# A change to a kernel

A Trainium2 kernel in raw Bass. Each change is traced through the code before it is run; then its result is given, and at the end why.

## The inputs

From the reference program:

~~~python
D_MODEL = 1024
BATCH = 1
SEQ = 256
DEPTH = 2
N_HEADS = 8
N_KV_HEADS = 2
HEAD_DIM = 64
GQA_GROUP = N_HEADS // N_KV_HEADS
ATTN_WIDTH = N_HEADS * HEAD_DIM
KV_WIDTH = N_KV_HEADS * HEAD_DIM
WINDOW = 128
BLOCK = 128
ROPE_THETA = 500000.0
ROT_DIM = HEAD_DIM // 4
POOL_SIZES = (2, 4, 8, 16)
POOL_WIDTH = D_MODEL // 2
POOL_GROUP = POOL_WIDTH // len(POOL_SIZES)
N_BRANCHES = 2
IN_WIDTH = ATTN_WIDTH + 2 * KV_WIDTH + POOL_WIDTH + N_BRANCHES * D_MODEL
D_FF = 2816
EPS = 1e-6
SSD_D_INNER = D_MODEL
SSD_HEADDIM = 64
SSD_HEADS = SSD_D_INNER // SSD_HEADDIM
SSD_GROUPS = 2
SSD_HPG = SSD_HEADS // SSD_GROUPS
SSD_STATE = 128
SSD_CONV = 4
SSD_CHUNK = 128
SSD_CONV_DIM = SSD_D_INNER + 2 * SSD_GROUPS * SSD_STATE
RET_HEADS = 4
RET_QK_DIM = 128
RET_HEAD_V = D_MODEL // RET_HEADS
RET_CHUNK = 128
ROPE_BASE = 10000.0
ATT_Q_HEADS = 16
ATT_KV_HEADS = 2
ATT_GROUP = ATT_Q_HEADS // ATT_KV_HEADS
ATT_HEAD_DIM = D_MODEL // ATT_Q_HEADS
ATT_BLOCK = 128
REL_BUCKETS = 32
def setup_inputs(seed=0):
    out = dict(first_inputs(seed))
    for name, value in second_inputs(seed + 1).items():
        if name != "x":
            out[name + "_2"] = value
    return out
def setup_inputs(seed=0):
    import zlib
    import numpy as np
    out = dict(_drawn_inputs(seed))
    spreads = {}
    factors = {'b_gate': 5.766, 'attn_sink': 8.0, 'attn_sinks_2': 6.973}
    for name, (base, spread) in spreads.items():
        noise = np.random.default_rng([zlib.crc32(name.encode()), seed]).standard_normal(out[name].shape)
        drawn = base * np.exp(spread * noise) if base else spread * noise
        out[name] = __import__('jax').numpy.asarray(drawn.astype(out[name].dtype))
    for name, factor in factors.items():
        out[name] = (out[name] * factor).astype(out[name].dtype)
    return out
~~~

## The kernel

This version passes the check below. Parts that the changes do not touch are left out, as marked.

~~~python
from contextlib import ExitStack
import numpy as np
import concourse.bass as bass
from concourse import mybir
ALU = mybir.AluOpType
ACT = mybir.ActivationFunctionType
AX = mybir.AxisListType
F32 = mybir.dt.float32
F32R = mybir.dt.float32r
ds = bass.ds
P = 128
EPS = 1e-6
SLOTS = 4
RAWS = 5
UNIT = 2048
NARROW = 256
PIECES = 8
class Table:
    def __init__(self, n, rounds):
        self.n, self.at, self.total = n, {}, [0] * n
        for uses in rounds:
            k = 0
            for name, places in uses:
                if isinstance(places, int):
                    places = [(k + i) % n for i in range(places)]
                for i, place in enumerate(places):
                    self.total[place] += 1
                    self.at[name, i] = (place, self.total[place])
                k = places[-1] + 1
    def use(self, name, i=0):
        return self.at[name, i]
MIXER_UNITS = (21, 56)
# ... lines 33 to 39 stand in the diff
SPLITS = (
    [("mixp", 2), ("turn_y", 4)],
    [("turn_r", 4), ("turn_s", 4), ("turn_y", 4)],
)
CHUNKS = (
    [("q", (0,)), ("kv", (1,)), ("p", (0,)), ("gate", (1, 0, 1)), ("pv0", (0,)), ("gate_b", (1,)), ("br_p", (1, 1)),
     ("br_a", (0, 1))],
    [("rqk", (0, 1)), ("akv", (0,)), ("aq", (1, 0)), ("rv", (1, 0)), ("rg", (1, 0)), ("gate_r", (1, 0)), ("pv0", (1,)),
     ("br_r", (0, 1)), ("gate_a0", (0,)), ("pv1", (1,)), ("gate_a1", (0,)), ("xbc", (1, 0, 1)), ("br_a", (0, 1)),
     ("z", (0, 1)), ("gate_s", (0, 0)), ("ys", (1, 1)), ("br_s", (1, 0))],
)
KV = 272
HEADS = (0, 3, 6, 9, 12, 14, 16)
def tables(depth):
    def every(of):
        return [[((b, l, name), n) for name, n in of[b]] for b in range(2) for l in range(depth)]
    norms = []
    for b in range(2):
        for l in range(depth):
            for name in ("f1", "m", "f2"):
                norms.append(((b, l, "pre_" + name), 2))
                if b and name == "m":
                    norms.append(((b, l, "s"), 1))
                if b:
                    norms.append(((b, l, "post_" + name), 2))
        if not b:
            norms.append(((b, depth - 1, "final"), 2))
    chunks = Table(2, every(CHUNKS))
    last = {}
    for b in range(2):
        for l in range(depth):
            ends = [chunks.use((b, l, name), c) for name in (("br_s",) if b else ("br_a",)) for c in range(2)]
            last[b, l] = {pair: (pair, 2 * n) for pair, n in ends}
    return dict(
        last=last,
        work=Table(4, every(WORK)),
        split=Table(1, every(SPLITS)),
        chunks=chunks,
        norms=Table(1, [norms]),
        squares=Table(1, [[u for u in norms if not u[0][2].startswith("post_")]]),
        means=Table(1, [[u for u in norms if not u[0][2].startswith("pre_")]]),
    )
def build(nc, a):
    depth, dm, d_ff = a["ffn1_w1"].shape
    kd = dm // P
    half = dm // 2
# ... lines 86 to 102 left out
    with ExitStack() as ctx:
        def sb(name, shape, dt=F32):
            return ctx.enter_context(nc.sbuf_tensor(name, shape, dt))
        def sem(name):
            return ctx.enter_context(nc.semaphore(name))
# ... lines 108 to 115 left out
        after = nc.alloc_sbuf_tensor_at("after", [P, 16, 2, P], F32, offset=nc.sbuf_base - 2 * kd * 2 * P * 4)
        ident = sb("ident", [P, P])
        field = sb("field", [P, 14400])
# ... lines 119 to 142 left out
        decay = blk[:, 0:1024].rearrange("p (h q) -> p h q", h=4)
        rope2 = blk[:, 1024:1536].rearrange("p (r s n) -> p r s n", r=2, s=2)
        rel_bias = blk[:, 1536:5632].rearrange("p (h k) -> p h k", h=16)
        work = [ctx.enter_context(nc.psum_tensor(f"work{i}", [P, 512], F32)) for i in range(4)]
# ... lines 147 to 153 left out
        A = dict(
            gate=[view(0, 2, dm), view(2048, 2, dm)],
            qk=view(4096, 2, 640), v=view(5888, 2, P),
            p=view(6144, 2, 512),
            qT=view(7168, 8, 2 * P), e=lambda g, r, hp: view(9216 + 512 * (4 * r + hp), 2, 2 * P), pooled=view(13312, 4, 2 * P),
# ... lines 159 to 162 left out
        R = dict(qk=view(2048, 2, dm), v=view(4096, 2, dm), g=view(6144, 2, dm), qT=view(8192, 8, 2 * P),
# ... lines 164 to 172 left out
        B = dict(q=view(11776, 2, dm), oT=view(11776, 4, 2 * P), k=view(13824, 2, P), v=view(14080, 2, P),
                 kk=view(2048, 2, 2, P), kT=view(3072, 2, 2 * P), qT=view(8192, 8, 2 * P), gate=view(9728, 2, dm), e=places)
# ... lines 175 to 191 left out
        sink_e = sm[:, 48:64].rearrange("p (r h) -> p r h", r=2)
        inv = sm[:, 64:80].rearrange("p (r h) -> p r h", r=2)
        raw_loaded = [sem(f"raw_loaded{s}") for s in range(RAWS)]
        hi_split = [sem(f"hi_split{s}") for s in range(SLOTS)]
        unit_split = [sem(f"unit_split{s}") for s in range(SLOTS)]
        unit_used = [sem(f"unit_used{s}") for s in range(SLOTS)]
        work_filled = [sem(f"work_filled{i}") for i in range(4)]
        work_read = [sem(f"work_read{i}") for i in range(4)]
        first_loaded = sem("first_loaded")
        first_hi = sem("first_hi")
        first_split = sem("first_split")
        heat_set = sem("heat_set")
        hi_turned = sem("hi_turned")
        consts_loaded = sem("consts_loaded")
        ident_loaded = sem("ident_loaded")
        x_loaded = [sem(f"x_loaded{r}") for r in range(2)]
        vec_loaded = sem("vec_loaded")
        gain1_loaded = sem("gain1_loaded")
        post_loaded = sem("post_loaded")
        blk_loaded = sem("blk_loaded")
        bias_loaded = [sem(f"bias_loaded{i}") for i in range(2)]
        chunk_read = [sem(f"chunk_read{i}") for i in range(2)]
        exponents_bounded = sem("exponents_bounded")
        dve_step = sem("dve_step")
        rows_ready = sem("rows_ready")
        tops_ready = sem("tops_ready")
        probs_ready = sem("probs_ready")
        totals_added = sem("totals_added")
        inv_ready = sem("inv_ready")
        probs_scaled = sem("probs_scaled")
        qk_turned = sem("qk_turned")
        probs_turned_low = sem("probs_turned_low")
        pv_done = sem("pv_done")
        out_hi = sem("out_hi")
        out_split = sem("out_split")
        gate_ready = sem("gate_ready")
        mixed_ready = sem("mixed_ready")
        table_ready = sem("table_ready")
        scratch_stored = sem("scratch_stored")
# ... lines 231 to 236 stand in the diff
        padded_ready = sem("padded_ready")
        conv_ready = sem("conv_ready")
        xc_ready = sem("xc_ready")
        sums_ready = sem("sums_ready")
        sums_stored = sem("sums_stored")
        sums_loaded = [sem(f"sums_loaded{i}") for i in range(4)]
        after_ready = sem("after_ready")
        decay_ready = sem("decay_ready")
        factors_ready = sem("factors_ready")
        scaled_ready = sem("scaled_ready")
        seg_ready = sem("seg_ready")
        y_done = sem("y_done")
        y_ready = sem("y_ready")
        h_ready = sem("h_ready")
        h_added = sem("h_added")
        half_summed = sem("half_summed")
        out_squared = sem("out_squared")
        h_turned = sem("h_turned")
        xt_hi_ready = sem("xt_hi_ready")
        xt_ready = sem("xt_ready")
        eps_added = sem("eps_added")
        squared = sem("squared")
        mean_ready = sem("mean_ready")
        rs_ready = sem("rs_ready")
        silu_ready = sem("silu_ready")
        hidden_ready = sem("hidden_ready")
        hidden_blocks = sem("hidden_blocks")
        hidden_turned = sem("hidden_turned")
        hidden_hi = sem("hidden_hi")
        hidden_split = sem("hidden_split")
        post_scaled = sem("post_scaled")
        exponent_set = sem("exponent_set")
        stored = sem("stored")
        def count(kind, block, l, name, i=0):
            return T[kind].use((block, l, name), i)
        def unit_count(pos):
            return pos % SLOTS, pos // SLOTS + 1
        def width(pos):
            return short.get(pos, UNIT)
# ... lines 276 to 309 left out
        def events(block, l, per, k):
            return l * per[block] + (per[0] * depth if block else 0) + k
        PASSES, ROWS, GATES = (1, 2), (0, 2), (8, 12)
        def key_tiles(block, r):
            return 2 if not block or r else 1
        def gain(name):
            return {"f1": 0, "m": 8, "f2": 16, "s": 24, "ret": 32}[name]
        block_ = ctx.enter_context(nc.Block())
        @block_.sync
        def _(sp):
            def load(pos, parts):
# ... lines 321 to 324 left out
                for dst, src in parts(raw[:, at, :]):
                    sp.dma_start(dst, src).then_inc(raw_loaded[at], 16)
# ... lines 327 to 329 left out
            def gate_up(block, name, l, j, k0):
                wg, wu, off, _ = w_f[block, name]
                def parts(dst):
                    d = dst.rearrange("p (t s n) -> p t s n", t=4, s=2)
# ... lines 334 to 336 left out
            def down(block, name, l, j):
                wd = a[w_f[block, name][3]].rearrange("l (t p) n -> l t p n", p=P)
                def parts(dst):
                    d = dst.rearrange("p (t n) -> p t n", t=2)
                    return tuple((d[:, t, :], wd[l, j * 2 + t, :, :]) for t in range(2))
                return parts
            def small(block, l, name):
# ... lines 344 to 348 left out
                if block:
                    src = {"f1": "ffn1_post_g_2", "f2": "ffn2_post_g_2", "m": "mix_post_g_2"}[name]
                    sp.dma_start(post[:, :], a[src][ds(l, 1), :].partition_broadcast(P)).then_inc(post_loaded, 16)
# ... lines 352 to 357 left out
            def mixer_small(block, l):
                if not block:
                    for dst, src in ((band, "band"), (window, "window")):
                        sp.dma_start(dst, a[src]).then_inc(blk_loaded, 16)
# ... lines 362 to 367 left out
            def ffn(block, name, l, between=lambda j: None):
# ... lines 369 to 371 left out
                else:
                    for t in (0, 2):
                        for dst, src in gate_up(block, name, l, 0, 0)(raw[:, 0, :]):
                            sp.dma_start(dst[:, t:t + 2, :], src[:, t:t + 2, :]) \
# ... lines 376 to 387 left out
            def whole(name, l, k0, c0, cols=512, kts=4):
                def parts(dst):
                    d = dst[:, 0:kts * cols].rearrange("p (t n) -> p t n", t=kts)
# ... lines 391 to 408 left out
            def mixer2(l):
# ... lines 410 to 415 left out
                def branch(i, between=lambda: None):
                    w = a["w_branch_2"].rearrange("l m (t p) n -> l m p t n", p=P)
                    for c in range(2):
                        for k in (0, 4):
                            def parts(dst, c=c, k=k):
                                d = dst.rearrange("p (t n) -> p t n", t=4)
# ... lines 422 to 428 left out
                for k in (0, 4):
                    def parts(dst, k=k):
                        d = dst[:, 0:4 * KV].rearrange("p (t n) -> p t n", t=4)
# ... lines 432 to 463 left out
            def second_block(j):
                if j == 1:
                    for dst, src in ((decay, a["decay"]), (rope2, a["rope2"])):
                        sp.dma_start(dst, src).then_inc(blk_loaded, 16)
# ... lines 468 to 479 left out
            for r in range(2):
                for c in range(2):
                    sp.wait_ge(h_ready, h_count(len(stages), r, c))
                    sp.dma_start(a["out"][0, r * P:(r + 1) * P, c * half:(c + 1) * half],
                                 h[:, r, c * half:(c + 1) * half]).then_inc(stored, 16)
            sp.wait_ge(stored, 64)
        @block_.gpsimd
        def _(pool):
# ... lines 488 to 490 left out
            def power(dst, src, n):
                nc.gpsimd.tensor_tensor(dst, src, minus_half[:, 0:1], ALU.pow).then_inc(rs_ready, 1)
# ... lines 493 to 502 left out
            def inverse(block, l, g, r):
                n = events(block, l, [2 * n for n in PASSES], 2 * g + r + 1)
# ... lines 505 to 540 left out
        def _(pe):
# ... lines 542 to 549 left out
            def transposes(bank, src, c):
                for t in range(2):
                    for r in range(2):
                        last = nc.tensor.transpose(work[bank][:, (2 * t + r) * P:(2 * t + r + 1) * P],
                                                   src[:, r, c + t * P:c + (t + 1) * P], ident[:, :])
                return last
            def turn(block, l, name, src, pairs, wait):
                for i in pairs:
# ... lines 558 to 560 left out
                    transposes(bank, src, 2 * i * P).then_inc(work_filled[bank], 1)
            def turned(block, l, name, i):
                bank, n = count("work", block, l, name, i)
                pe.wait_ge(work_read[bank], n + 1)
# ... lines 565 to 596 left out
            def ffn(block, name, l):
# ... lines 598 to 619 left out
                def down_part(pos, r, c, k0, first=False, end=False):
                    slot, n = unit_count(pos)
                    for t in range(2):
                        last = product(yt_hi, yt_lo, k0 + t, r, pos, t * dm + c * half, half,
# ... lines 624 to 670 left out
            def part(block, l, name, i, q, pos, r, x, kts=4, cols=512, units=2, turn_name=None):
# ... lines 672 to 676 left out
                for t in range(kts):
                    kt = kts * q + t
                    if turn_name and r == 0 and kt % 2 == 0:
                        turned(block, l, turn_name, kt // 2)
# ... lines 681 to 687 left out
            def project_out(block, l, pos):
                def rows(c, q, r, turn_name=None):
# ... lines 690 to 695 left out
                    for t in range(4):
                        kt = 4 * q + t
                        if turn_name and kt % 2 == 0:
                            turned(block, l, turn_name, kt // 2)
# ... lines 700 to 711 left out
            def fill(block, l, name, i=0):
                bank, n = count("work", block, l, name, i)
                pe.wait_ge(work_read[bank], n)
                return work[bank], work_filled[bank]
# ... lines 716 to 729 left out
            def probs_turned(block, l, g, r, e):
                nk = key_tiles(block, r)
                for hp in range(4):
                    bank, filled = fill(block, l, f"probsT{g}{r}", hp)
                    pe.wait_ge(probs_scaled, events(block, l, [8 * n for n in PASSES], 8 * g + 4 * r + hp + 1))
# ... lines 735 to 739 left out
            def values(block, l, g, r, e, v, kv):
# ... lines 741 to 745 left out
                for i in range(0, 4, 2):
                    for s in range(2):
                        if block or r:
                            turned(block, l, f"probsT{g}{r}", i + s)
# ... lines 750 to 758 left out
            def turn_mixed(block, l, c):
                turn(block, l, "turn_y", mixed2 if block else A["gate"][0], (2 * c, 2 * c + 1), lambda i: pe.wait_ge(
                    mixed_ready, events(block, l, (4, 4), 2 * c + 2)))
            def mixer1(l):
# ... lines 763 to 769 left out
                def both(name, i, q):
                    for r in range(2):
                        rows(name, i, q, r)
# ... lines 773 to 775 left out
                both("gate", 0, 0)
                pe.wait_ge(blk_loaded, events(0, l, (48, 48), 48))
# ... lines 778 to 789 left out
                for i in range(2):
                    bank, filled = fill(0, l, "mixp", i)
                    turned(0, l, "pool", i)
# ... lines 793 to 797 left out
                both("gate", 1, 0)
                pe.wait_ge(qk_turned, l + 1)
                scores(0, l, 0, 0, lambda hp: A["qT"][:, hp, :], lambda hp: A["qT"][:, 4 + hp // 2, :])
                both("gate", 1, 1)
                scores(0, l, 0, 1, lambda hp: A["qT"][:, hp, :], lambda hp: A["qT"][:, 4 + hp // 2, :])
                both("gate", 2, 0)
                both("gate", 2, 1)
                both("gate_b", 0, 0)
                both("gate_b", 0, 1)
                probs_turned(0, l, 0, 1, A["e"])
                turned(0, l, "mixp", 0)
                turned(0, l, "mixp", 1)
                both("br_p", 0, 0)
                values(0, l, 0, 1, A["e"], A["v"], lambda hp: hp // 2)
                rows("br_p", 1, 0, 0)
                values(0, l, 0, 0, A["e"], A["v"], lambda hp: hp // 2)
                rows("br_p", 1, 0, 1)
                pair, n = chunk_count(0, l, "pv0")
                pe.wait_ge(chunk_read[pair], n)
                both("br_a", 0, 0)
                rows("br_a", 1, 0, 0)
                turn_mixed(0, l, 0)
                rows("br_a", 1, 0, 1)
                project_out(0, l, m + 17)
            def mixer2(l):
                m = first_unit[1, l, "m"]
                xt, yt = (xt_hi, xt_lo), (yt_hi, yt_lo)
                def chunk(name, c, first, x=xt, turn_name=None, **kw):
                    project(1, l, name, c, (m + first, m + first + 1), x, turn_name=turn_name, **kw)
                def transposed(name, src, tiles, k0=0):
                    for i in range(tiles // 2):
                        bank, n = count("work", 1, l, name, k0 + i)
                        pe.wait_ge(work_read[bank], n)
                        transposes(bank, src, 2 * i * P).then_inc(work_filled[bank], 1)
                def half(name, c, q, first, r, x=xt, turn_name=None):
                    part(1, l, name, c, q, m + first + q, r, x, turn_name=turn_name)
                def both(name, c, q, first, x=xt, turn_name=None):
                    for r in range(2):
                        half(name, c, q, first, r, x, turn_name)
                pair, _ = count("chunks", 1, l, "rqk")
                first_chunk(number[1, l, "m"], m, lambda r: acc[2 * pair + r][:, :])
                chunk("rqk", 1, 2)
# ... lines 840 to 857 stand in the diff
                transposed("qkT", B["q"], 8)
                both("rv", 1, 0, 12)
                pe.wait_ge(rows_ready, events(1, l, ROWS, 2))
                transposed("qkT", B["kk"].rearrange("p r g n -> p r (g n)"), 2, 4)
                both("rv", 1, 1, 12)
                for i in range(5):
                    turned(1, l, "qkT", i)
                def attend(g, r):
                    scores(1, l, g, r, lambda hp: B["qT"][:, 4 * g + hp, :], lambda hp: B["kT"][:, g, :])
                def turn_probs(g, r):
                    probs_turned(1, l, g, r, B["e"])
                def gather(g, r):
                    values(1, l, g, r, B["e"], B["v"], lambda hp: g)
                attend(0, 0)
                chunk("rg", 0, 14)
                for c in range(2):
                    pair, n = chunk_count(1, l, "rv", c)
                    pe.wait_ge(chunk_read[pair], n)
                for i in range(4):
                    r, hp = divmod(i, 2)
                    bank, filled = fill(1, l, "ret", i)
                    for s in range(2):
                        hd = 2 * hp + s
                        turned(1, l, "decay", hd)
                        v = slice(hd * 256, hd * 256 + 256)
                        last = nc.tensor.matmul(bank[:, s * 256:(s + 1) * 256], R["w"][:, hd, r * P:(r + 1) * P],
                                                R["v"][:, 0, v], start=True, stop=not r)
                        if r:
                            last = nc.tensor.matmul(bank[:, s * 256:(s + 1) * 256], R["w"][:, hd, 2 * P:3 * P],
                                                    R["v"][:, 1, v], start=False, stop=True)
                    last.then_inc(filled, 1)
                chunk("rg", 1, 16)
                turn_probs(0, 0)
                both("gate_r", 0, 0, 18)
                attend(0, 1)
                both("gate_r", 0, 1, 18)
                both("gate_r", 1, 0, 20)
                gather(0, 0)
                turn(1, l, "turn_r", R["g"], range(4), lambda i: pe.wait_ge(ret_ready, l + 1))
                both("gate_r", 1, 1, 20)
                turn_probs(0, 1)
                both("br_r", 0, 0, 22, yt, "turn_r")
                gather(0, 1)
                attend(1, 0)
                both("br_r", 0, 1, 22, yt, "turn_r")
                both("br_r", 1, 0, 24, yt)
                attend(1, 1)
                both("br_r", 1, 1, 24, yt)
                both("gate_a0", 0, 0, 26)
                turn_probs(1, 0)
                both("gate_a0", 0, 1, 26)
                gather(1, 0)
                turn_probs(1, 1)
                both("gate_a1", 0, 0, 28)
                gather(1, 1)
                both("gate_a1", 0, 1, 28)
# ... lines 914 to 923 left out
                def turn_xbc(pairs):
                    for i in pairs:
                        bank, n = count("work", 1, l, "xbcT", i)
                        pe.wait_ge(work_read[bank], n)
                        transposes(bank, S["rows"], 2 * i * P).then_inc(work_filled[bank], 1)
                pe.wait_ge(out_split, l + 1)
                both("br_a", 0, 0, 36, yt)
# ... lines 931 to 935 left out
                both("br_a", 0, 1, 36, yt)
# ... lines 937 to 948 left out
                both("z", 1, 0, 42)
                turn_xs(1)
                both("z", 1, 1, 42)
# ... lines 952 to 977 left out
                half("gate_s", 0, 0, 44, 0)
                half("gate_s", 0, 0, 44, 1)
                carried()
                heads(range(0, 3))
                half("gate_s", 0, 1, 44, 0)
                heads(range(3, 6))
                half("gate_s", 0, 1, 44, 1)
                heads(range(6, 8))
                half("gate_s", 1, 0, 46, 0)
                heads(range(8, 11))
                half("gate_s", 1, 0, 46, 1)
                heads(range(11, 16))
                half("gate_s", 1, 1, 46, 0)
                turn(1, l, "turn_s", S["y"], range(4), lambda i: pe.wait_ge(y_ready, 2 * l + (1 + i // 2)))
                half("gate_s", 1, 1, 46, 1)
                chunk("br_s", 0, 48, yt, "turn_s")
                both("br_s", 1, 0, 50, yt)
                turn_mixed(1, l, 0)
                both("br_s", 1, 1, 50, yt)
# ... lines 997 to 1003 left out
        def _(act):
# ... lines 1005 to 1020 left out
            def turn_hi(block, l, name, pairs, dst, k0, scale):
                for i in pairs:
                    bank, n = count("work", block, l, name, i)
                    act.wait_ge(work_filled[bank], n)
                    for t in range(2):
                        s = vec[:, scale[2 * i + t]:scale[2 * i + t] + 1] if isinstance(scale, list) else scale
                        last = nc.scalar.activation(dst[:, k0 + 2 * i + t, :], work[bank][:, t * 256:(t + 1) * 256],
                                                    ACT.Copy, scale=s)
                    last.then_inc(hi_turned, 1)
            def squares(src, k, to):
                for r in range(2):
                    last = nc.scalar.activation(to[:, r * dm:(r + 1) * dm], src[:, r, :], ACT.Square,
# ... lines 1033 to 1037 left out
            def square_out(stage, pos, r):
                slot, n = used_count(pos, r)
                summed, m = half_count(stage, r)
                for c in range(2):
# ... lines 1042 to 1046 left out
                    nc.scalar.activation(junk[:, i * half:(i + 1) * half], acc[i][:, :], ACT.Square,
                                         scale=dm ** -0.5, accum_out=sq[:, i:i + 1]).then_inc(out_squared, 1)
            def square_added(r):
                for c in range(2):
                    act.wait_ge(h_added, 2 * r + c + 1)
                    i = 2 * r + c
                    last = nc.scalar.activation(junk[:, i * half:(i + 1) * half], h[:, r, c * half:(c + 1) * half],
# ... lines 1054 to 1165 left out
            def take(block, l, name, i, pos, parts, func=ACT.Copy):
                pair, _ = count("chunks", block, l, name, i)
                for r in range(2):
                    slot, n = used_count(pos, r)
                    act.wait_ge(unit_used[slot], n)
                    for cols, dst in parts:
                        last = nc.scalar.activation(dst(r), acc[2 * pair + r][:, cols], func, scale=rs[:, r:r + 1])
                    last.then_inc(chunk_read[pair], 1)
            def copy_bank(block, l, name, i, dst):
                bank, n = count("work", block, l, name, i)
                act.wait_ge(work_filled[bank], n)
                nc.scalar.copy(dst, work[bank][:, :].rearrange("p (t n) -> p t n", t=2)).then_inc(work_read[bank], 1)
# ... lines 1178 to 1182 left out
            def softmax(block, l, g, r, e):
                cols = P * key_tiles(block, r)
                act.wait_ge(tops_ready, events(block, l, [2 * n for n in PASSES], 2 * g + r + 1))
# ... lines 1186 to 1192 left out
            def scale_probs(block, l, g, r, e):
                act.wait_ge(inv_ready, events(block, l, [2 * n for n in PASSES], 2 * g + r + 1))
# ... lines 1195 to 1199 left out
            def values_high(block, l, g):
                pair, _ = count("chunks", block, l, f"pv{g}")
                for c in range(2):
                    act.wait_ge(pv_done, events(block, l, [4 * n for n in PASSES], 4 * g + 2 + c + 1))
                    nc.scalar.copy(yt_hi[:, 4 + 2 * c:6 + 2 * c, :], acc[2 * pair + c][:, :].rearrange("p (t n) -> p t n", t=2)) \
                        .then_inc(out_hi, 1)
            def copy_probs(block, l, g, r, e):
                n = 2 * P * key_tiles(block, r)
                for hp in range(4):
                    bank, m = count("work", block, l, f"probsT{g}{r}", hp)
                    act.wait_ge(work_filled[bank], m)
                    nc.scalar.copy(e(g, r, hp).rearrange("p s n -> p (s n)"), work[bank][:, 0:n]).then_inc(work_read[bank], 1)
            def mixer1(l):
# ... lines 1213 to 1220 left out
                take(0, l, "q", 0, m + 1, [(slice(0, 512), lambda r: A["qk"][:, r, 0:512])])
                through(5)
                take(0, l, "kv", 0, m + 2, [(slice(0, P), lambda r: A["qk"][:, r, 512:640]),
# ... lines 1224 to 1227 left out
                for i in range(2):
                    copy_bank(0, l, "pool", i, A["pooled"][:, 2 * i:2 * i + 2, :])
# ... lines 1230 to 1235 left out
                through(12)
                scale_probs(0, l, 0, 0, A["e"])
                gate(0, l, "gate", 1, A["gate"][0][:, :, 512:1024], 1)
                softmax(0, l, 0, 1, A["e"])
                through(13)
                scale_probs(0, l, 0, 1, A["e"])
                gate(0, l, "gate", 2, A["gate"][1][:, :, 0:512], 2)
                through(15)
                copy_probs(0, l, 0, 1, A["e"])
                through(16)
                gate(0, l, "gate_b", 0, A["gate"][1][:, :, 512:1024], 3)
                values_high(0, l, 0)
                through(19)
                turn_hi(0, l, "turn_y", range(2), yt_hi, 0, 0.5)
                through(20)
                turn_hi(0, l, "turn_y", range(2, 4), yt_hi, 0, 0.5)
                through(22)
                enter(number[0, l, "f2"], "add")
            def mixer2(l):
                m = first_unit[1, l, "m"]
                at = [m + 4]
                def ahead(n):
                    for _ in range(n):
                        split(at[0])
                        at[0] += 1
                def through(u):
                    ahead(m + u + 1 - at[0])
                def rows(name, c, last, dst, func=ACT.Copy):
                    take(1, l, name, c, m + last, [(slice(0, 512), lambda r: dst[:, r, c * 512:(c + 1) * 512])], func)
                ahead(1)
                act.wait_ge(rs_ready, norm_count(1, l, "pre_m", 1))
                rows("rqk", 0, 1, R["qk"])
                through(5)
                rows("rqk", 1, 3, R["qk"])
                through(6)
                take(1, l, "akv", 0, m + 5, [(slice(0, P), lambda r: B["k"][:, r, :]),
                                             (slice(P, 2 * P), lambda r: B["v"][:, r, :]),
                                             (slice(2 * P, KV), lambda r: dt_x[:, r, :])])
                through(8)
# ... lines 1275 to 1282 stand in the diff
                    copy_bank(1, l, "qkT", i, B["qT"][:, 2 * i:2 * i + 2, :])
                through(14)
                copy_bank(1, l, "qkT", 4, B["kT"])
                through(15)
                rows("rv", 1, 13, R["v"])
                through(16)
                softmax(1, l, 0, 0, B["e"])
                act.wait_ge(dt_abs_ready, l + 1)
                nc.scalar.activation(dt_e[:, :, :], dt_abs[:, :, :], ACT.Exp, scale=-1.0)
                nc.scalar.activation(a_exp, row[:, 16:32], ACT.Exp).then_inc(dt_exp_ready, 1)
                through(17)
                scale_probs(1, l, 0, 0, B["e"])
                rows("rg", 0, 15, R["g"], ACT.Silu)
                through(19)
                rows("rg", 1, 17, R["g"], ACT.Silu)
                copy_probs(1, l, 0, 0, B["e"])
                through(21)
                softmax(1, l, 0, 1, B["e"])
                through(22)
                gate(1, l, "gate_r", 0, mixed2[:, :, 0:512], 0)
                scale_probs(1, l, 0, 1, B["e"])
                turn_hi(1, l, "turn_r", range(4), yt_hi, 0, [gain("ret") + t for t in range(kd)])
                through(23)
                copy_probs(1, l, 0, 1, B["e"])
                through(24)
                gate(1, l, "gate_r", 1, mixed2[:, :, 512:1024], 1)
                pair, n = count("chunks", 1, l, "pv0")
                for c in range(2):
                    act.wait_ge(pv_done, events(1, l, [4 * n for n in PASSES], 2 + c + 1))
                    nc.scalar.copy(B["oT"][:, 2 * c:2 * c + 2, :], acc[2 * pair + c][:, :].rearrange("p (t n) -> p t n", t=2)) \
                        .then_inc(chunk_read[pair], 1)
                through(25)
                softmax(1, l, 1, 0, B["e"])
                through(27)
                scale_probs(1, l, 1, 0, B["e"])
                softmax(1, l, 1, 1, B["e"])
                through(28)
                scale_probs(1, l, 1, 1, B["e"])
                through(29)
                copy_probs(1, l, 1, 0, B["e"])
# ... lines 1323 to 1340 left out
                def take_xbc(i):
                    bank, n = count("work", 1, l, "xbcT", i)
                    act.wait_ge(work_filled[bank], n)
# ... lines 1344 to 1424 left out
        def _(dve):
# ... lines 1426 to 1475 left out
            def add(stage, pos, r, by, signal):
                for c in range(2):
                    summed(stage, pos, r, c)
                    hh = h[:, r, c * half:(c + 1) * half]
                    nc.vector.scalar_tensor_tensor(hh, acc[2 * r + c][:, :], by, hh, ALU.mult, ALU.add) \
                        .then_inc(signal, 1)
            def scale_out(stage, r, c, by):
                i = 2 * r + c
                dve.wait_ge(out_squared, square_count(stage, r, c))
                nc.vector.scalar_tensor_tensor(tmp[:, i, :], acc[i][:, :], by, post[:, c * half:(c + 1) * half],
# ... lines 1486 to 1492 left out
            def add_normed(stage, r, by):
# ... lines 1494 to 1497 left out
                for c in range(2):
                    hh = h[:, r, c * half:(c + 1) * half]
                    nc.vector.scalar_tensor_tensor(hh, tmp[:, i + c, :], rp[:, r:r + 1], hh, ALU.mult, ALU.add) \
                        .then_inc(h_ready, 1)
            def norm_final(r):
# ... lines 1503 to 1507 left out
                for c in range(2):
                    hh = h[:, r, c * half:(c + 1) * half]
                    nc.vector.scalar_tensor_tensor(hh, hh, rp[:, r:r + 1], post[:, c * half:(c + 1) * half], ALU.mult,
# ... lines 1511 to 1556 left out
            def ffn(block, name, l):
# ... lines 1558 to 1566 left out
                def turn_blocks(step):
                    dve.wait_ge(hidden_ready, silus_before + 2 * step + 2)
                    for i in range(4):
                        for o in range(4):
                            src = hid[32 * i:32 * i + 32, :, :].rearrange("p r (t n) -> p t r n", t=2)
                            dst = hid_t[32 * o:32 * o + 32, :, :].rearrange("p t (r n) -> p t r n", r=2)
                            last = nc.vector.transpose(dst[:, :, :, 32 * i:32 * i + 32], src[:, :, :, 32 * o:32 * o + 32])
# ... lines 1574 to 1618 left out
            def add_bias(block, l, name, i, pos, g, slot_, c, rows=range(2)):
                pair, _ = count("chunks", block, l, name, i)
                for r in rows:
                    slot, n = used_count(pos, r)
                    dve.wait_ge(unit_used[slot], n)
                    nc.vector.scalar_tensor_tensor(g[:, r, :], acc[2 * pair + r][:, :], rs[:, r:r + 1],
                                                   bias[:, slot_, c * half:(c + 1) * half], ALU.mult, ALU.add) \
# ... lines 1626 to 1631 left out
            def mask_scores(block, l, g, r, e, by_head, sink):
                cols = P * key_tiles(block, r)
                for hp in range(4):
                    bank, n = count("work", block, l, f"scores{g}{r}", hp)
                    dve.wait_ge(work_filled[bank], n)
# ... lines 1637 to 1648 left out
            def values_low(block, l, g):
                pair, _ = count("chunks", block, l, f"pv{g}")
                for c in range(2):
                    dve.wait_ge(out_hi, events(block, l, (2, 3), (block + c + 1)))
# ... lines 1653 to 1656 left out
            def gated(block, l, name, c, pos, g, k, rows=range(2)):
                pair, _ = count("chunks", block, l, name, c)
                dve.wait_ge(gate_ready, events(block, l, GATES, k))
                for r in rows:
                    slot, n = used_count(pos, r)
                    dve.wait_ge(unit_used[slot], n)
                    gg = g[:, r, c * half:(c + 1) * half]
                    nc.vector.scalar_tensor_tensor(gg, gg, 1.0, acc[2 * pair + r][:, :], ALU.add, ALU.mult) \
                        .then_inc(chunk_read[pair], 1)
            def mixer1(l):
# ... lines 1667 to 1677 left out
                def turn_q():
                    for o in range(4):
                        for i in range(4):
                            x = A["qk"][32 * i:32 * i + 32, :, 0:512].rearrange("p r (t n) -> p t r n", t=4)
                            y = A["qT"][32 * o:32 * o + 32, 0:4, :].rearrange("p t (r n) -> p t r n", r=2)
                            nc.vector.transpose(y[:, :, :, 32 * i:32 * i + 32], x[:, :, :, 32 * o:32 * o + 32])
                def turn_k():
                    for o in range(4):
                        c = 32 * (o % 2)
                        for i in range(4):
                            x = A["qk"][32 * i:32 * i + 32, :, 512:640].rearrange("p r (g n) -> p g r n", g=2)
                            y = A["qT"][32 * o:32 * o + 32, 4:6, :].rearrange("p g (r n) -> p g r n", r=2)
                            last = nc.vector.transpose(y[:, :, :, 32 * i:32 * i + 32], x[:, :, :, c:c + 32])
                    last.then_inc(qk_turned, 1)
                def turn_probs(outs):
                    dve.wait_ge(probs_scaled, events(0, l, [8 * n for n in PASSES], 4))
                    for o in outs:
# ... lines 1695 to 1703 left out
                heads = [A["qk"][:, r, :].rearrange("p (h d) -> p h d", d=64) for r in range(2)]
# ... lines 1705 to 1719 left out
                dve.wait_ge(bias_loaded[0], events(0, l, (16, 32), 16))
# ... lines 1721 to 1724 left out
                dve.wait_ge(blk_loaded, events(0, l, (48, 48), 48))
# ... lines 1726 to 1730 left out
                dve.wait_ge(bias_loaded[1], events(0, l, (16, 16), 16))
# ... lines 1732 to 1745 left out
                for c in range(2):
                    for r in range(2):
                        gated(0, l, "br_a", c, m + 15 + c, A["gate"][0], 2 * c + 2, (r,))
                        pair, n = chunk_count(0, l, "br_a", c, r)
                        dve.wait_ge(chunk_read[pair], n)
                        g = [A["gate"][i][:, r, c * half:(c + 1) * half] for i in range(2)]
                        nc.vector.tensor_tensor(g[0], g[0], g[1], ALU.add).then_inc(mixed_ready, 1)
                    through(19 + c)
                    turn_lo(0, l, "turn_y", (2 * c, 2 * c + 1), yt_hi, yt_lo, 0, 0.5)
                through(22)
                enter(number[0, l, "f2"], "add", 1.0)
            def mixer2(l):
                m = first_unit[1, l, "m"]
                dve.sem_clear(dve_step)
                done[0] = 0
                at = [m + 4]
                def ahead(n):
                    for _ in range(n):
                        split(at[0])
                        at[0] += 1
                def through(u):
                    ahead(m + u + 1 - at[0])
                tt, stt, ts = nc.vector.tensor_tensor, nc.vector.scalar_tensor_tensor, nc.vector.tensor_scalar
                through(6)
                dve.wait_ge(blk_loaded, 48 * depth + 96)
                pair, n = chunk_count(1, l, "rqk", 1)
                dve.wait_ge(chunk_read[pair], n)
                pair, n = chunk_count(1, l, "rqk", 0)
                dve.wait_ge(chunk_read[pair], n)
                for r in range(2):
                    x = R["qk"][:, r, :].rearrange("p (h d) -> p h d", h=8)
                    a_, b_ = R["rope"]
                    wide = lambda i, c0, c1: rope2[:, r, i, c0:c1].unsqueeze(1).broadcast_to([P, 8, c1 - c0])
                    mark(tt(a_, x, wide(0, 0, P), ALU.mult))
                    mark(tt(b_[:, :, 0:64], x[:, :, 64:P], wide(1, 0, 64), ALU.mult))
                    mark(tt(b_[:, :, 64:P], x[:, :, 0:64], wide(1, 64, P), ALU.mult))
                    settle()
                    last = tt(x, a_, b_, ALU.add)
                    if not r:
                        mark(last)
# ... lines 1786 to 1791 stand in the diff
                mark(tt(dt_x, dt_x, row[:, 0:16].unsqueeze(1).broadcast_to([P, 2, 16]), ALU.add))
# ... lines 1793 to 1800 stand in the diff
                    bank, n = count("work", 1, l, "decay", i)
                    dve.wait_ge(work_filled[bank], n)
                    tt(R["w"][:, i, 0:2 * P], work[bank][:, 0:2 * P], decay[:, i, :], ALU.mult)
                    tt(R["w"][:, i, 2 * P:3 * P], work[bank][:, 2 * P:3 * P], decay[:, i, 0:P], ALU.mult) \
                        .then_inc(work_read[bank], 1)
                through(15)
                def mask(g, r):
                    mask_scores(1, l, g, r, B["e"], lambda r, hs: rel_bias[:, 8 * g:8 * g + 8, (0 if r else P):2 * P][:, hs, :],
                                row[:, 48 + 8 * g:56 + 8 * g])
                mask(0, 0)
                through(17)
                for i in range(4):
                    bank, n = count("work", 1, l, "ret", i)
                    dve.wait_ge(work_filled[bank], n)
                    for s in range(2):
                        mark(nc.vector.bn_stats(bn[:, 2 * i + s, :], work[bank][:, s * 256:(s + 1) * 256]))
                settle()
                for i in range(8):
                    mark(nc.vector.bn_aggr(mv[:, i, :], bn[:, i, :]))
                settle()
                ts(ret_var, mv[:, :, 1], EPS, None, ALU.add).then_inc(ret_var_ready, 1)
                for i in range(4):
                    r, hp = divmod(i, 2)
                    bank, n = count("work", 1, l, "ret", i)
                    for s in range(2):
                        hd = 2 * hp + s
                        last = ts(R["v"][:, r, hd * 256:(hd + 1) * 256], work[bank][:, s * 256:(s + 1) * 256],
                                  mv[:, 2 * i + s, 0:1], None, ALU.subtract)
                    last.then_inc(work_read[bank], 1)
                through(19)
                for c in range(2):
                    pair, n = chunk_count(1, l, "rg", c)
                    dve.wait_ge(chunk_read[pair], n)
                dve.wait_ge(ret_rstd_ready, l + 1)
                for i in range(4):
                    bank, n = count("work", 1, l, "ret", i)
                    dve.wait_ge(work_read[bank], n + 1)
                for r in range(2):
                    for hd in range(4):
                        g = R["g"][:, r, hd * 256:(hd + 1) * 256]
                        last = stt(g, R["v"][:, r, hd * 256:(hd + 1) * 256], ret_rstd[:, 4 * r + hd:4 * r + hd + 1], g,
# ... lines 1842 to 1846 left out
                dve.wait_ge(bias_loaded[0], events(1, l, (16, 32), 16))
                add_bias(1, l, "gate_r", 0, m + 19, mixed2[:, :, 0:512], 0, 0)
                through(22)
                turn_lo(1, l, "turn_r", range(4), yt_hi, yt_lo, 0, [gain("ret") + t for t in range(kd)])
# ... lines 1851 to 1861 left out
                dve.wait_ge(bias_loaded[1], events(1, l, (16, 16), 16))
                add_bias(1, l, "gate_a0", 0, m + 27, B["gate"][:, :, 0:512], 1, 0)
                through(30)
                dve.wait_ge(out_hi, events(1, l, (2, 3), 1))
# ... lines 1866 to 1895 left out
                dve.wait_ge(work_filled[bank], n)
# ... lines 1897 to 1917 left out
                def mix_a(c):
# ... lines 1919 to 1921 left out
                    g = [x[:, :, c * half:(c + 1) * half] for x in (mixed2, B["gate"])]
# ... lines 1923 to 1934 left out
                def rows_xs(c):
                    for r in range(2):
                        bank, n = count("work", 1, l, "xsT", 2 * c + r)
                        dve.wait_ge(work_filled[bank], n)
                        src = work[bank][:, :].rearrange("p (h d) -> p h d", h=8)
                        put = lambda k: S[k][:, r, c * 512:(c + 1) * 512].rearrange("p (h d) -> p h d", h=8)
                        by = lambda v: v.unsqueeze(2).broadcast_to([P, 8, 64])
                        mark(tt(put("xdt"), src, by(dt[:, r, 8 * c:8 * c + 8]), ALU.mult))
                        tt(put("skip"), src, by(row[:, 32 + 8 * c:40 + 8 * c]), ALU.mult).then_inc(work_read[bank], 1)
# ... lines 1944 to 1949 left out
                for g in range(2):
                    bank, n = count("work", 1, l, "cb", g)
                    dve.wait_ge(work_filled[bank], n)
                    if not g:
                        dve.wait_ge(work_filled[count("work", 1, l, "cb", 1)[0]], count("work", 1, l, "cb", 1)[1])
                    blocks = work[bank][:, 0:3 * P].rearrange("p (i q) -> p i q", i=3)[:, 0:3:2, :]
                    tt(S["cb"][:, g, 0:2 * P].rearrange("p (i q) -> p i q", i=2), blocks,
# ... lines 1957 to 1961 left out
                def carry(g):
                    bank, n = count("work", 1, l, "mid", g)
                    dve.wait_ge(work_filled[bank], n)
# ... lines 1965 to 2008 left out
                dve.wait_ge(bias_loaded[0], events(1, l, (16, 32), 32))
# ... lines 2010 to 2026 left out
                dve.wait_ge(gate_ready, events(1, l, GATES, 12))
# ... lines 2028 to 2030 left out
                for c in range(2):
                    pair, _ = count("chunks", 1, l, "br_s", c)
                    for r in range(2):
                        slot, n = used_count(m + 49 + 2 * c, r)
                        dve.wait_ge(unit_used[slot], n)
                        gg = gs[:, r, c * half:(c + 1) * half]
# ... lines 2037 to 2040 left out
                    for r in range(2):
                        g = [x[:, r, c * half:(c + 1) * half] for x in (mixed2, gs)]
# ... lines 2043 to 2053 left out
def constants():
# ... lines 2055 to 2057 left out
    def rope(base, n):
        c, s = np.cos(ang(base, n)).astype(f), np.sin(ang(base, n)).astype(f)
        both = np.stack([np.concatenate([c, c], 1), np.concatenate([-s, s], 1)], 1)
        return np.ascontiguousarray(both.reshape(2, P, 2, n).transpose(1, 0, 2, 3), dtype=f)
# ... lines 2062 to 2069 left out
    decay = np.stack([np.where(diff >= 0, np.exp(np.maximum(diff, 0) * np.log(1.0 - 2.0 ** (-5.0 - i))), 0.0)
# ... lines 2071 to 2078 left out
    c = {
# ... lines 2080 to 2082 left out
        "decay": decay.transpose(1, 0, 2), "one_hot": one_hot, "unseen": unseen,
# ... lines 2084 to 2117 left out
~~~

## The check

Each version is built for the chip and then run in the instruction-level simulator with its race detector on. The run must end, and the outputs must be finite and agree with the reference within bounds. A version can fail by a data race, a semaphore race, a deadlock, NaN or inf, wrong values, a read of memory that it has not written, or a refusal by the build. The simulator fills memory that was never written with NaN and refuses most reads of bytes that still belong to an earlier tile.

## Change 1, to the kernel above

~~~diff
--- before.py
+++ after.py
@@ -33,7 +33,7 @@
 WORK = (
     [("pool", 2), ("mixp", 2), ("scores00", 4), ("scores01", 4), ("probsT01", 4),
      ("turn_y", 4)],
-    [("rqkT", 4), ("decay", 4), ("qkT", 5), ("scores00", 4), ("ret", 4), ("probsT00", 4), ("scores01", 4), ("turn_r", 4),
+    [("decay", 4), ("qkT", 5), ("scores00", 4), ("ret", 4), ("probsT00", 4), ("scores01", 4), ("turn_r", 4),
      ("probsT01", 4), ("scores10", 4), ("scores11", 4), ("probsT10", 4), ("probsT11", 4),
      ("acs", 1), ("xbcT", 6), ("xsT", 4), ("cb", 2), ("mid", 2), ("turn_s", 4), ("turn_y", 4)],
 )
@@ -231,6 +231,7 @@
         ret_var_ready = sem("ret_var_ready")
         ret_rstd_ready = sem("ret_rstd_ready")
         ret_ready = sem("ret_ready")
+        rqk_turned = sem("rqk_turned")
         dt_abs_ready = sem("dt_abs_ready")
         dt_exp_ready = sem("dt_exp_ready")
         da_ready = sem("da_ready")
@@ -840,18 +841,14 @@
                 chunk("akv", 0, 4, cols=KV)
                 chunk("aq", 0, 6)
                 chunk("aq", 1, 8)
-                pe.wait_ge(rows_ready, events(1, l, ROWS, 1))
-                transposed("rqkT", R["qk"], 8)
-                half("rv", 0, 0, 10, 0)
-                half("rv", 0, 0, 10, 1)
+                both("rv", 0, 0, 10)
+                both("rv", 0, 1, 10)
+                pe.wait_ge(rqk_turned, l + 1)
                 for i in range(4):
                     bank, filled = fill(1, l, "decay", i)
-                    turned(1, l, "rqkT", i // 2)
-                    turned(1, l, "rqkT", 2 + i // 2)
                     nc.tensor.matmul(bank[:, 0:2 * P], R["qT"][:, 4 + i, 0:P], R["qT"][:, i, :], start=True, stop=True)
                     nc.tensor.matmul(bank[:, 2 * P:3 * P], R["qT"][:, 4 + i, P:2 * P], R["qT"][:, i, P:2 * P],
                                      start=True, stop=True).then_inc(filled, 1)
-                both("rv", 0, 1, 10)
                 for c in range(2):
                     pair, n = chunk_count(1, l, "aq", c)
                     pe.wait_ge(chunk_read[pair], n)
@@ -1275,8 +1272,6 @@
                 rows("aq", 0, 7, B["q"])
                 through(10)
                 rows("aq", 1, 9, B["q"])
-                for i in range(4):
-                    copy_bank(1, l, "rqkT", i, R["qT"][:, 2 * i:2 * i + 2, :])
                 through(13)
                 rows("rv", 0, 11, R["v"])
                 for i in range(4):
@@ -1786,6 +1781,15 @@
                         settle()
                         through(8)
                 last.then_inc(rows_ready, 1)
+                def blocks(src, dst, outs):
+                    for o in outs:
+                        for i in range(4):
+                            x = src[32 * i:32 * i + 32, :, :].rearrange("p r (t n) -> p t r n", t=8)
+                            y = dst[32 * o:32 * o + 32, :, :].rearrange("p t (r n) -> p t r n", r=2)
+                            last = nc.vector.transpose(y[:, :, :, 32 * i:32 * i + 32], x[:, :, :, 32 * o:32 * o + 32])
+                    return last
+                dve.wait_ge(rows_ready, events(1, l, ROWS, 1))
+                blocks(R["qk"], R["qT"], (0,))
                 through(9)
                 pair, n = chunk_count(1, l, "akv")
                 dve.wait_ge(chunk_read[pair], n)
@@ -1793,8 +1797,7 @@
                 settle()
                 stt(dt_abs, dt_x, -1.0, dt_x, ALU.mult, ALU.max).then_inc(dt_abs_ready, 1)
                 through(11)
-                bank, n = count("work", 1, l, "rqkT", 3)
-                dve.wait_ge(work_filled[bank], n)
+                blocks(R["qk"], R["qT"], (1, 2, 3)).then_inc(rqk_turned, 1)
                 place_k(B["kk"], lambda r: B["k"][:, r, :]).then_inc(rows_ready, 1)
                 through(12)
                 for i in range(4):
~~~

### Trace

1. The diff, hunk by hunk.
   - WORK, block 1: `("rqkT", 4)` is removed, which touches PSUM banks work0..3 and their counts.
   - A new semaphore `rqk_turned` is added.
   - PE: the `rows_ready` first wait, the rqk transposes and the `turned(... "rqkT" ...)` waits go. Both halves of rv 0 now come before decay, followed by `pe.wait_ge(rqk_turned, l + 1)`.
   - ACT: four `copy_bank` calls into `R["qT"]` go.
   - DVE: `blocks` is added, with a wait on its own `rows_ready`. Output row group 0 comes before `through(9)`, and groups 1 to 3 come after `through(11)` with the increment. The wait on `work_filled` of rqkT 3 before `place_k` goes.

2. Bank table. `Table` resets `k = 0` at each round. Before, rqkT took places 0,1,2,3, k became 4, and decay took 4%4=0,1,2,3. Now decay takes 0,1,2,3 directly, and qkT takes 0,1,2,3,0 in both versions. Each bank loses one use, one fill increment and one read increment per layer of block 1. In layer 0 of block 1 decay now has the n that rqkT had in its bank, and in layer 1 one less, so `fill` waits on `work_read[bank] >= n` for the same previous user. Producers and consumers shown take n from `count`, so they shift together. The left-out FFN code cannot be checked for constants, but no printed count is a constant of this table. Closed.

3. Transpose indices. `R["qk"]` is [128, 2, 1024]. With t=8, x is [32, 8, 2, 32] at columns t*128+32o. y is `qT[32o.., t, r*128+32i..]`. For i=1, o=2: qT[64+a, t, r*128+32+b] = qk[32+b, r, 128t+64+a]. For i=0, o=0: qT[a, t, 128r+b] = qk[b, r, 128t+a]. The last, i=3, o=3, fills rows 96..127 and tokens 96..127. PE formerly placed source column tile 2i+t and row r at `(2*t+r)*P`, which the copy split into `qT[:, 2i+t, r*128..]`: the same layout. All 16 block pairs are issued: o=0 gives 4 instructions, o=1..3 give 12. Decay's `R["qT"][:, 4+i]` and `[:, i]` find k and q as before.

4. Legality. The Trainium skill states that the VectorE transpose works on 32x32 blocks, SBUF to SBUF. Each access has partition dim 32 and three free dims (8, 2, 32), the rank that `turn_q` also uses with (4, 2, 32). There is one input, so the two-input quadrant hazard does not arise. Writes end in SBUF, so no PSUM write rule applies.

5. RAW on `R["qk"]`. Could DVE transpose stale rope output? The skill warns that DVE's drain does not make a same-engine read-after-write safe. `dve.wait_ge(rows_ready, events(1, l, ROWS, 1))` gives 2l+1: 1 for l=0, 3 for l=1. Per layer two increments occur, rope's last and `place_k`'s. At l=0, value 1 can only come from the r=1 rope add. At l=1, values 1 and 2 come from layer 0, so 3 is again the rope add. The r=0 add is marked and settled. Closed by that wait.

6. RAW on `R["qT"]` by PE. `rqk_turned` is incremented once per layer by the sixteenth transpose, and PE waits for l+1. Do the unsignalled fifteen finish first? The skill gives VectorE a strict FIFO queue and puts the increment on instruction completion, and groups 0 to 3 are issued before or with the signalling instruction. `turn_q` and `turn_k` carry one increment at the end in the same way. The first group is also followed by DVE work for units 9 to 11.

7. Aliases of `R["qT"]`, view 8192..10239. `B["qT"]` is the same region. ACT writes it from the qkT banks after `work_filled`. PE fills those after the decay matmuls in program order, and those follow `rqk_turned`. So DVE write, PE read and ACT overwrite are chained. Earlier users: DVE has waited for both rqk `chunk_read`s before rope, which come after ACT's normalization work, and PE's rqk products come after the f1 stage. If rope scratch lies here, step 5's wait covers its final read too. Its exact place is left out.

8. Alias of `R["qk"]`, 2048..4095, with `B["kk"]`, 2048..2559. The removed `work_filled` wait protected PE's read of qk from `place_k`. Now the reader is DVE itself, just before `place_k`. Is the unguarded write-after-read a race? Both are on DVE's FIFO, the earlier transpose consumes its input before the later instruction writes, and the skill's same-engine warning concerns reads after writes. The `settle()` after the r=0 rope add also covers a write-after-read on the scratch, so the printed code does not prove that such a pair may go unguarded. This stays a small risk. The write-after-write between the rope add and `place_k` is closed by the `rows_ready` wait.
   - `B["kT"]`, 3072..3583, is written by ACT after the fifth qkT transpose, which follows `rows_ready` 2l+2 and `rqk_turned`. Closed.

9. `R["v"]`: rv 0 is now complete before PE waits for DVE's transposes. ACT's write of `R["v"]` waits for `unit_used` of m+11. PE needs DVE's split of m+11, issued in `through(11)` after rope and the `rows_ready` wait. Even scratch inside v would be dead. The later transposes touch only qk and qT, neither of which overlaps v at 4096..6143. Closed by `through(11)`.

10. Deadlock. PE reaches `rqk_turned` after using m+10 and m+11. DVE needs akv's `chunk_read` and splits up to m+11. ACT supplies akv after unit 5, then aq 0 after m+7, aq 1 after m+9, then `through(13)`. Slot of m+13 is that of m+9, already used by PE before its new wait. Raw m+13 replaces m+8, which DVE split during rope. So ACT's hi splits of m+11 need nothing behind the new wait. rv 0 is on pair 1, freed by ACT reading aq 0. DVE then increments `rqk_turned`, runs `place_k` and `through(12)` (slot of m+8, free), and waits for decay, which PE now fills. PE's qkT transposes then wait for DVE's decay reads. No cycle.

11. Accumulation. Putting rv q=1 right after q=0 keeps the order on pair 1's acc banks. Decay writes work0..3, separate tensors. The matmul start flags are unchanged.

12. Names. `def blocks` is later rebound by `blocks = work[bank]...` in the same function. Both calls come before the rebinding, and the `def` runs again for each l. `last` inside it is local. Closed by order of execution.

13. Weighing. No certain fault appears: layout, counts, waits and slots agree. The riskiest new access is `place_k` overwriting `R["qk"]` right after the DVE transposes, closed by the single in-order DVE queue, with hidden placement of other field tenants second. The forecast is a pass.

Verdict before the run: it passes the check (chance of passing: 83 in 100).

### Result

The version failed with a data race.

~~~text
RaceCondition: Single-core race (core 0)
WRITE(field) without proper synchronization with prior op READ(field) which is DVE instruction #1600, but this WRITE is only synchronized with DVE instructions through #1596.
Prior Instruction I-20079 : DVE StreamTranspose out=[dt.float32@field_set+468992:[[14400, 32], [128, 16], [1, 32]]] in=[dt.float32@field_set+2080:[[14400, 32], [128, 8], [1024, 2], [1, 32]]] 
Current Instruction I-20091 : DVE TensorCopy out=[dt.float32@field_set+2048:[[14400, 128], [1, 256]]] in=[dt.float32@field_set+13824:[[14400, 128], [64, 2], [0, 2], [1, 64]]] 
~~~

## Trying a fix

Step 8 raised this pair. DVE #1600 (I-20079), the first transpose of `blocks(R["qk"], R["qT"], (1, 2, 3))`, reads field from 2080; I-20091, the copy of `place_k`, writes 2048..2303, ordered only through #1596. Queue order does not suffice; DVE itself must wait for `rqk_turned`.

~~~diff
--- before.py
+++ after.py
@@ -1799,4 +1799,5 @@
                 through(11)
                 blocks(R["qk"], R["qT"], (1, 2, 3)).then_inc(rqk_turned, 1)
+                dve.wait_ge(rqk_turned, l + 1)
                 place_k(B["kk"], lambda r: B["k"][:, r, :]).then_inc(rows_ready, 1)
                 through(12)
~~~

The wait counts the last transpose of layer l, and completion on the in-order DVE queue covers the fifteen before it, so both row halves of `place_k` follow every read of `R["qk"]`. The increment stands before the wait on the same engine and depends on nothing later, so no deadlock arises, and no count moves. The remaining risk is a later race over `R["qT"]` or the left-out rope scratch, hidden by the first stop; the printed chains make it small. Chance of passing: 90 in 100.

The patched version passed the check.

The passing run confirms that the wait closes the reported pair and that no second fault was behind it for the check; the patched version was not run on a chip. The patch cures the fault for the check and keeps the whole change. Issuing the last twelve transposes before `through(11)` and waiting after it would be another place, untried.

## Why change 1 failed

The deciding rule comes from the message: queue order alone does not order a DVE write after an earlier DVE read of the same bytes. Before the change PE read `R["qk"]`, and the removed `dve.wait_ge(work_filled[bank], n)` on rqkT 3 ordered that read before `place_k`.

A chip is probably unharmed (not run). The skill's model of held Vector instructions has one start only after all earlier ones finish if its start quadrant differs from the last. The last transpose reads and writes from quadrant 3, while the copy starts at quadrant 0.

On a chip. Only the checker objects to this; by the code and the pages no harm to the result on a chip follows (not run).

The trace in hindsight. Step 8 found the exact pair and left it as "a small risk". It took issue order as enough for the check, and leaned on the skill's same-engine warning being about reads after writes.

The same step had the contrary evidence. In the rope loop a `settle()` stands between the r=0 add, which reads `a_` and `b_`, and the r=1 products, which overwrite them. The passing code thus has a wait over a same-engine write-after-read. Between the twelve transposes and `place_k` no wait is printed.

Step 13 turned the open risk into a closure by calling the pair "closed by the single in-order DVE queue", and its statement that the waits agree fails for the same reason. Step 1 had listed the removed wait, and step 8 named its duty and the new reader, but neither asked for a wait in its place. The layout of step 3 and the `rqk_turned` value of step 6 hold against the printed lines.

To carry over. When a change moves a buffer's last reader onto the engine that next overwrites it and drops the old cross-engine wait, look for a completion wait between that read and the overwrite. In raw Bass under this race detector, DVE queue order is not enough, even where the chip may be safe.
